# A change to a kernel

A Trainium2 kernel in raw Bass. Each change is traced through the code before it is run; then its result is given, and at the end why.

## The inputs

From the reference program:

~~~python
D_MODEL = 1024
BATCH = 1
SEQ = 512
DEPTH = 1
N_META = 16
HEAD_DIM = 64
SWA_Q_HEADS = D_MODEL // (2 * HEAD_DIM)
SWA_KV_HEADS = max(SWA_Q_HEADS // 4, 1)
SWA_GROUP = SWA_Q_HEADS // SWA_KV_HEADS
FOX_HEADS = D_MODEL // (2 * HEAD_DIM)
SWA_Q_W = SWA_Q_HEADS * HEAD_DIM
SWA_KV_W = SWA_KV_HEADS * HEAD_DIM
FOX_W = FOX_HEADS * HEAD_DIM
D_MIX = SWA_Q_W + FOX_W
OFF_QA = SWA_Q_W
OFF_KA = OFF_QA + SWA_KV_W
OFF_VA = OFF_KA + SWA_KV_W
OFF_QB = OFF_VA + FOX_W
OFF_KB = OFF_QB + FOX_W
OFF_VB = OFF_KB + FOX_W
D_PROJ = OFF_VB + FOX_HEADS
WINDOW = 128
BLOCK = 128
N_BUCKETS = 32
MAX_DISTANCE = 128
D_FF = -(-8 * D_MODEL // (3 * 256)) * 256
EPS = 1e-6
NEG_INF = -1e30
CHUNK = 64
A_HEADS = 8
A_DK = 128
A_DV = 128
A_QK = A_HEADS * A_DK
A_V = A_HEADS * A_DV
CONV_W = 4
CONV_CH = 2 * A_QK + A_V
B_HEADS = 8
B_DK = 128
B_DV = 128
B_K = B_HEADS * B_DK
B_V = B_HEADS * B_DV
IN_SPLITS = (A_QK, A_QK, A_V, A_HEADS, A_HEADS, A_V, B_K, B_V, B_K, B_V, D_MODEL, D_MODEL)
def setup_inputs(seed=0):
    out = dict(first_inputs(seed))
    for name, value in second_inputs(seed + 1).items():
        if name != "x":
            out[name + "_2"] = value
    return out
def setup_inputs(seed=0):
    import zlib
    import numpy as np
    out = dict(_drawn_inputs(seed))
    spreads = {}
    factors = {'sinks': 8.0,
     'norm1_2': 4.811,
     'a_onorm_2': 19.729,
     'b_lower_bound_2': 31.036,
     'b_onorm_2': 64.0,
     'norm2_2': 30.224,
     'final_norm_2': 8.08}
    for name, (base, spread) in spreads.items():
        noise = np.random.default_rng([zlib.crc32(name.encode()), seed]).standard_normal(out[name].shape)
        drawn = base * np.exp(spread * noise) if base else spread * noise
        out[name] = jnp.asarray(drawn.astype(out[name].dtype))
    for name, factor in factors.items():
        out[name] = (out[name] * factor).astype(out[name].dtype)
    return out
~~~

## The kernel

This version passes the check below. Parts that the changes do not touch are left out, as marked.

~~~python
from contextlib import ExitStack
import numpy as np
import concourse.bass as bass
from concourse import mybir
F32 = mybir.dt.float32
F32R = mybir.dt.float32r
I32 = mybir.dt.int32
U32 = mybir.dt.uint32
ALU = mybir.AluOpType
ACT = mybir.ActivationFunctionType
AX = mybir.AxisListType.X
P = 128
D = 1024
DT = D // P
META = 16
SEQ = 512
L = META + SEQ
HL = L // 2
TT = SEQ // P
# ... lines 20 to 32 left out
PH = 8
TOPK = 16
NKEYS = 128
NEXP = NKEYS * NKEYS
PAIRS = PH * TOPK
UV = 8
PARTS = 4
PART = PAIRS // PARTS
NPARTS = TT * PARTS
# ... lines 42 to 49 left out
TILE = {"toeplitz": 0}
_at = 1
for _name, _n in STREAM:
    TILE[_name] = _at
# ... lines 54 to 78 left out
def build(nc, xT, weights, params, consts, placing, toeplitz, sinks, keys, final_norm, experts, out):
    with ExitStack() as ctx:
        def sb(name, shape, dt=F32):
            return ctx.enter_context(nc.sbuf_tensor(name, shape, dt))
        def sem(name):
            return ctx.enter_context(nc.semaphore(name))
# ... lines 85 to 87 left out
        ps = ctx.enter_context(nc.psum_tensor("ps", [P, 8, 512], F32))
# ... lines 89 to 111 left out
        arena = sb("arena", [P, 8 * DT * SEQ])
# ... lines 113 to 120 left out
        def param(name):
            a, b = PARAM[name]
            return par[:, a:b]
        ident, ones, causal = const("ident"), const("ones"), const("causal")
        level_mask = const("level").rearrange("p (l i) -> p l i", i=P)
        sel = const("sel").rearrange("p (h i) -> p h i", i=P)
        conv_w = param("conv").rearrange("p (t j) -> p t j", j=4)
        w_f = param("w_f").rearrange("p (k h) -> p k h", h=H)
        w_beta = param("w_beta").rearrange("p (k h) -> p k h", h=H)
        w_alpha = param("w_alpha").rearrange("p (k h) -> p k h", h=H)
# ... lines 131 to 140 left out
        B = [at * slot for at in range(9)]
# ... lines 142 to 160 left out
        rstd2 = region(B[4] + slot // 2, SEQ)
# ... lines 162 to 167 left out
        def tokens(n):
            return region(B[n], DT, SEQ)
        def parts(n):
            return slots_r[n][:, :, :]
        def blocks(n):
            return region(B[n], TT, H, P)
        rows = region(B[6], SEQ)
        rowG, rowE = region(B[6] + SEQ, SEQ), region(B[6] + 2 * SEQ, SEQ)
        rowX, rowY = region(B[5], SEQ), region(B[5] + SEQ, SEQ)
        glast = sb("glast", [P, H, NC])
        state = sel
        vnew = sb("vnew", [P, H, P])
        rowT = vnew[:, 0:TT, :]
        wide = vnew[:, 0:7, :].rearrange("p a b -> p (a b)")
        lbound = sb("lbound", [P, 4, H])
        consts_in = sem("consts_in")
        h_moved = sem("h_moved")
        toe_out = sem("toe_out")
        bias_in = sem("bias_in")
        chunk_in = [sem(f"chunk_in{i}") for i in range(RING)]
        chunk_done = sem("chunk_done")
        hi_ready = sem("hi_ready")
        w_ready = sem("w_ready")
        full_ready = sem("full_ready")
        xhi_ready = sem("xhi_ready")
        low_moved = sem("low_moved")
        ff_upper = sem("ff_upper")
        evac = sem("evac")
# ... lines 196 to 222 left out
        s = {name: sem(name) for name in (
# ... lines 224 to 228 left out
            "sc_mm", "sc_taken", "idx_ready", "gate_in", "gate_exp", "tok_mm", "tok_out",
            "dots", "gelu", "diag", "v_used", "y_ready", "y_act", "y_out", "stored")}
        uv_in = [sem(f"uv_in{i}") for i in range(UV)]
        block = ctx.enter_context(nc.Block())
        def meet(eng, n):
            eng.drain().then_inc(phase, 1)
            eng.wait_ge(phase, 3 * n)
        ITEMS = [(tt, kind, hd) for tt in range(TT + 1) for kind in range(2) for hd in range(H)]
        def item(n):
# ... lines 238 to 246 left out
            half, tile = (hd // 4, hd % 4) if kind == 0 else (hd % 2, hd // 2)
            return tt, kind, hd, q0, qn, segs, col, slice(HD * half, HD * half + HD), tile
        uv = region(0, UV, 2 * D)
        at = UV * 2 * D
        sk = region(at, 2 * PH, NKEYS); at += 2 * PH * NKEYS
        qpk = region(at, 2 * PH, SEQ); at += 2 * PH * SEQ
        fin_g = region(at, D); at += D
        diag = region(at, UV, P); at += UV * P
# ... lines 255 to 265 left out
        gates = region(at, TT, PAIRS); at += TT * PAIRS
        assert at <= 8 * slot, at
        h2tok = [ring[:, i, :, :].rearrange("p a b -> p (a b)") for i in range(TT)]
        outb, squares = (w_hi_f[:, i, :, :].rearrange("p a b -> p (a b)") for i in range(2))
        hdot = sb("hdot", [P, UV])
        hgel = sb("hgel", [P, UV])
        gsum = sb("gsum", [P, 2])
        @block.sync
        def _(sp):
# ... lines 275 to 288 left out
            sp.wait_ge(s["stored"], 16 * TT)
        @block.tensor
        def _(pe):
            mm, tr = nc.tensor.matmul, nc.tensor.transpose
# ... lines 293 to 298 left out
            def banks():
                n = count["evac"]
                count["evac"] += 1
                if n >= 3:
                    pe.wait_ge(evac, n - 2)
# ... lines 304 to 308 left out
            def project(tiles, src, width, fresh=False, after=None):
                for n in range(tiles):
                    w = take()
                    b = banks()
                    halves = 2 if width > 512 else 1
                    hw = width // halves
                    for half in range(halves):
                        cs = slice(half * hw, half * hw + hw)
                        for k in range(DT):
                            if fresh and n == 0 and half == 0:
                                count["norm"] += 1
                                pe.wait_ge(norm_ready, count["norm"])
                            last = three(ps[:, b + half, 0:hw], [p[:, k, :] for p in w], [x[:, k, cs] for x in src],
                                         k == 0, k == DT - 1)
                    last.then_inc(chunk_done, 1)
                    if after:
                        after(n)
            def token_major(tiles, src, meta):
                for n in range(tiles):
                    at = count["evac"]
                    count["evac"] += 1
                    pe.wait_ge(evac, at if meta or n == 0 else at - 1)
# ... lines 331 to 341 left out
                pe.wait_ge(evac, count["evac"])
# ... lines 343 to 364 left out
            pe.wait_ge(consts_in, 16 * 5)
# ... lines 366 to 370 left out
            pe.wait_ge(evac, 1)
# ... lines 372 to 383 left out
            pe.wait_ge(bias_in, 16 * (TT + 2))
# ... lines 385 to 393 left out
            def scores(n):
                tt, kind, hd, q0, qn, segs, cols, rws, tile = item(n)
# ... lines 396 to 410 left out
            def turn(n):
                tt, kind, hd, q0, qn, segs, cols, rws, tile = item(n)
# ... lines 413 to 419 left out
            def weigh(n):
                tt, kind, hd, q0, qn, segs, cols, rws, tile = item(n)
# ... lines 422 to 470 left out
            hi2 = n_hi[:, :, META:L]
# ... lines 472 to 500 left out
            for which in range(3):
                src = (rowE, rowG, rows)[which]
                for hd in range(H):
                    if bc >= 4:
                        pe.wait_ge(s["bc_taken"], bc - 3)
                    mm(ps[:, bc % 4, :], sel[0:H, hd, :], src[0:H, :], start=True, stop=True).then_inc(s["bc_ready"], 1)
# ... lines 507 to 585 left out
            for c in range(NC):
# ... lines 587 to 594 left out
                for g in range(2):
# ... lines 596 to 599 left out
                    for j in range(4):
                        hd = 4 * g + j
                        mm(ps[:, 2 + g, j * C:(j + 1) * C], state[:, hd, :], QD[:, hd, c * C:(c + 1) * C],
                           start=True, stop=False)
                        mm(ps[:, 2 + g, j * C:(j + 1) * C], vnew[r, hd, :], AT[r, t, hd, r], start=False, stop=True)
                    for j in range(4):
                        hd = 4 * g + j
                        last = mm(ps[:, 4 + g, j * P:(j + 1) * P], KD[r, t, hd, :], vnew[r, hd, :], start=True, stop=True)
# ... lines 608 to 611 left out
            project(8, (hi2, parts(7)), SEQ, True)
            meet(pe, 15)
            project(8, (parts(3), parts(4)), SEQ)
            project(8, (hi2, parts(7)), SEQ)
            meet(pe, 16)
            project(8, (hi2, parts(7)), SEQ)
            token_major(8 // PAIR, (hi2, parts(7)), False)
            project(8, (hi2, parts(7)), SEQ)
            meet(pe, 17)
            QB, KB, QL, KL = tokens(6), tokens(3), tokens(0), tokens(8)
            for lv in range(len(LEVELS) + 1):
                for half in range(2):
                    u = 2 * lv + half
# ... lines 625 to 627 left out
                    for t in range(TT):
                        n = TT * u + t
                        if n >= 8:
                            pe.wait_ge(s["lev_taken"], n - 7)
                        for j in range(4):
                            hd, cs = 4 * half + j, slice(t * P, (t + 1) * P)
                            last = mm(ps[:, n % 8, j * P:(j + 1) * P], (KL if lv else KB)[:, hd, cs],
# ... lines 635 to 640 left out
            AT2, QE, VI, KD2 = blocks(2), tokens(7), blocks(5), blocks(0)
            for c in range(NC):
                t, r = c // 2, slice(C * (c % 2), C * (c % 2) + C)
                for g in range(2):
# ... lines 645 to 647 left out
                    for j in range(4):
                        hd = 4 * g + j
                        mm(ps[:, 2 + g, j * C:(j + 1) * C], state[:, hd, :], QE[:, hd, c * C:(c + 1) * C],
                           start=True, stop=False)
                        mm(ps[:, 2 + g, j * C:(j + 1) * C], VI[r, t, hd, :], AT2[r, t, hd, r], start=False, stop=True)
                    for j in range(4):
                        hd = 4 * g + j
                        last = mm(ps[:, 4 + g, j * P:(j + 1) * P], KD2[r, t, hd, :], VI[r, t, hd, :], start=True, stop=True)
                    last.then_inc(s["os_ready"], 1)
            meet(pe, 19)
            normr = region(B[4], 8, SEQ)
            head_sums(2)
            meet(pe, 20)
            project(8, (hi2, parts(6)), SEQ, True)
            meet(pe, 21)
            project(8, (parts(5), parts(3)), SEQ)
# ... lines 664 to 690 stand in the diff
                t = n // PARTS
                yb = 2 * (t % 2)
                if n + 2 < NPARTS:
                    key_scores(n + 2)
                if n % PARTS == 0:
                    if t >= 2:
                        pe.wait_ge(s["y_out"], t - 1)
                    for half in range(2):
                        for j in range(3):
                            mm(ps[:, yb + half, :], h_all[:, 4 * half + j, META + t * P:META + (t + 1) * P],
                               wide[:, (3 - j) * P:(7 - j) * P], start=(j == 0), stop=False)
                with pe.Fori(0, PART // UV) as i:
                    for j in range(UV):
                        pe.wait_ge(s["diag"], (i * UV) + (n * PART + j + 1))
                        for half in range(2):
                            last = mm(ps[:, yb + half, :], diag[:, j, :], uv[:, j, D + half * 512:D + half * 512 + 512],
                                      start=False, stop=False)
                        last.then_inc(s["v_used"], 1)
                if n % PARTS == PARTS - 1:
                    for half in range(2):
                        last = mm(ps[:, yb + half, :], h_all[:, 4 * half + 3, META + t * P:META + (t + 1) * P],
                                  wide[:, 0:4 * P], start=False, stop=True)
                    last.then_inc(s["y_ready"], 1)
        @block.scalar
        def _(act):
# ... lines 716 to 721 left out
            def upper(n):
# ... lines 723 to 725 left out
                fn(w_hi[:, n % PAIR], ring[:, n % RING], ACT.Copy).then_inc(hi_ready, 1)
            def tile():
                count["chunk"] += 1
                act.wait_ge(chunk_done, count["chunk"])
                if count["chunk"] + 1 < CHUNKS:
                    upper(count["chunk"] + 1)
            def split(full, hi, wait=True):
                if wait:
                    count["full"] += 1
                    act.wait_ge(full_ready, count["full"])
                fn(hi, full, ACT.Copy).then_inc(xhi_ready, 1)
            def low_parts_back(n):
                act.wait_ge(low_moved, low_parts_moved(n))
                for k in range(DT):
                    fn(parts(n)[:, k, :], tokens(n)[:, k, :], ACT.Copy).then_inc(norm_ready, 1)
            def square(dst, src):
                fn(dst, src, ACT.Square).then_inc(sq_ready, 1)
            def squares_of_h(first):
                for k in range(DT):
                    count["h"] += 1
                    act.wait_ge(h_ready, count["h"])
                    square(n_all[:, k, first:L], h_all[:, k, first:L])
            def inverse_root(width, rstd=rstd):
# ... lines 749 to 752 left out
                link(fn(rstd[:, 0:width].rearrange("p (a b) -> p a b", b=hw), ps[:, 6:6 + halves, 0:hw], ACT.Ln,
                        scale=1.0 / D, bias=small[:, 0:1]))
                fn(rstd[:, 0:width], rstd[:, 0:width], ACT.Exp, scale=-0.5).then_inc(rstd_ready, 1)
            def bank_of(name, n):
                return 2 * ((TILE[name] + n) % 3)
# ... lines 758 to 764 left out
            act.dma_start(con[:, :], consts).then_inc(consts_in, 16)
            act.dma_start(par[:, :], params).then_inc(consts_in, 16)
            act.dma_start(toe_c, toeplitz).then_inc(consts_in, 16)
            act.dma_start(h_all[:, :, :], xT.rearrange("(k p) t -> p k t", p=P)).then_inc(consts_in, 16)
            act.dma_start(sink, sinks.partition_broadcast(P)).then_inc(consts_in, 16)
            act.wait_ge(consts_in, 16 * 5)
# ... lines 771 to 776 left out
            fn(toe_r[0:H, :].rearrange("p (a b) -> p a b", b=512), ps[0:H, 0:2, :], ACT.Copy).then_inc(evac, 1)
            act.wait_ge(evac, 1)
            act.dma_start(scratch.ap(), toe_r[0:H, :]).then_inc(toe_out, 16)
            act.wait_ge(toe_out, 16)
            act.dma_start(bias_wr, bass.AP(scratch, 0, [[1, P], [TOE, H], [1, 2 * WIN]])).then_inc(bias_in, 16)
# ... lines 782 to 790 left out
            fn(f_row[0:H, :].rearrange("p (a b) -> p a b", b=HL), ps[0:H, 6:8, 0:HL], ACT.Identity,
               bias=param("b_forget")[0:H, :]).then_inc(f_act, 1)
# ... lines 793 to 795 left out
            for n in range(13):
                tile()
                fn(view2(qk1[:, n, :]), two("in1", n), ACT.Copy,
                   scale=HD ** -0.5 if n < 4 or 5 <= n < 9 else 1.0).then_inc(evac, 1)
            meet(act, 1)
            for n in range(3):
# ... lines 802 to 805 left out
                fn(v1[:, 1:5, n * 256:n * 256 + w], ps[:, 0:4, 0:w],
                   ACT.Copy).then_inc(evac, 1)
# ... lines 808 to 812 left out
            def exps(n):
                tt, kind, hd, q0, qn, segs, cols, rws, tl = item(n)
# ... lines 815 to 818 left out
                fn(prob[0:qn, n % 4, 0:w], logit[0:qn, n % 2, 0:w], ACT.Exp, bias=small[0:qn, 32 + n % 4:33 + n % 4],
                   accum_out=small[0:qn, 36 + n % 4:37 + n % 4]).then_inc(exp_done, 1)
            def take_turned(n):
                tt, kind, hd, q0, qn, segs, cols, rws, tl = item(n)
# ... lines 823 to 830 left out
            def take_mixed(n):
                tt, kind, hd, q0, qn, segs, cols, rws, tl = item(n)
                act.wait_ge(mixed, n + 1)
                fn(mix1[rws, tl + 4 * kind, q0:q0 + qn], ps[rws, 6 + n % 2, 0:qn], ACT.Copy).then_inc(mixed_taken, 1)
# ... lines 835 to 844 left out
            for n in range(8):
                tile()
                square(view2(y1_squares[:, n, :]), two("out1", n))
                fn(view2(y1[:, n, :]), two("out1", n), ACT.Copy).then_inc(evac, 1)
# ... lines 849 to 855 left out
            def upper_ahead(i, j):
                act.wait_ge(chunk_in[(c0 + j + 2) % RING], (i + ((c0 + j + 2) // RING + 1)) * 16)
                act.wait_ge(chunk_done, i * 4 + (c0 + j + 1))
                fn(w_hi[:, (c0 + j) % PAIR], ring[:, (c0 + j + 2) % RING], ACT.Copy).then_inc(hi_ready, 1)
# ... lines 860 to 867 left out
            for n in range(DT):
# ... lines 869 to 871 left out
                fn(view2(y1[:, n, :]), two("down", n), ACT.Copy).then_inc(evac, 1)
# ... lines 873 to 877 left out
            hi2 = n_hi[:, :, META:L]
# ... lines 879 to 884 left out
            fn(rowX[0:H, :], ps[0:H, 7, :], ACT.Identity, bias=param("dt_bias")[0:H, :]).then_inc(s["row_act"], 1)
# ... lines 886 to 888 left out
            for n in range(25):
                if n < 24:
# ... lines 891 to 893 left out
                    fn(cx[:, n % 2, 3:3 + SEQ], ps[:, bank_of("a_q", n), :], ACT.Copy).then_inc(evac, 1)
# ... lines 895 to 899 left out
            def head_norms(quads, source, scale):
# ... lines 901 to 908 left out
                for q in range(quads):
# ... lines 910 to 912 left out
                    fn(r, r, ACT.Exp, scale=-0.5).then_inc(s["l2_rstd"], 1)
# ... lines 914 to 922 left out
            fn(small[0:H, 4:5], param("a_log")[0:H, :], ACT.Exp).then_inc(s["row_act"], 1)
            act.wait_ge(s["row_dve"], 3)
            fn(rowE[0:H, :], rowG[0:H, :], ACT.Exp)
            fn(rows[64:64 + H, :], rowX[0:H, :], ACT.Exp).then_inc(s["row_act"], 1)
            act.wait_ge(s["rowT_ready"], 1)
            fn(rowT[:, :, :], ps[:, 0, :].rearrange("p (t r) -> p t r", r=P), ACT.Copy).then_inc(s["rowT_taken"], 1)
# ... lines 929 to 933 left out
            for t in range(TT):
                fn(DEC[:, t], DEC[:, t], ACT.Exp).then_inc(s["dec_exp"], 1)
# ... lines 936 to 961 left out
            for g in range(8):
                act.wait_ge(s["tr_ready"], 16 + g + 1)
                fn(quad(X, g), bank(g % 2), ACT.Copy).then_inc(s["tr_taken"], 1)
            for lv in range(1, len(LEVELS)):
                for g in range(8):
# ... lines 967 to 970 left out
                    fn(quad(T1, g), bank(g % 2), ACT.Copy).then_inc(s["inv_t_taken"], 1)
            meet(act, 11)
            U, WT = blocks(5), blocks(1)
            for g in range(8):
                act.wait_ge(s["uw_ready"], g + 1)
                fn(quad(U, g), bank(g % 2), ACT.Copy)
                fn(quad(WT, g), bank(2 + g % 2), ACT.Copy).then_inc(s["uw_taken"], 1)
            meet(act, 12)
            def outputs(OT, done):
                for n in range(2 * NC):
                    c, g = n // 2, n % 2
                    act.wait_ge(s["os_ready"], done + n + 1)
                    fn(OT[:, 4 * g:4 * g + 4, c * C:(c + 1) * C], ps[:, 2 + g, 0:4 * C].rearrange("p (j i) -> p j i", i=C),
                       ACT.Copy).then_inc(s["o_taken"], 1)
            act.dma_start(tokens(7), low_rest.ap()).then_inc(low_moved, 16)
# ... lines 986 to 990 left out
            def gates_of(name, func, full=None, hi=None):
                for n in range(8 + (full is not None)):
                    if n >= 1 and full is not None:
                        act.wait_ge(evac, TILE[name] + n)
                        split(full[:, n - 1, :], hi[:, n - 1, :], False)
# ... lines 996 to 998 left out
                    at = TILE[name] + n
                    if n >= 2:
                        act.wait_ge(evac, at - 1)
                    fn(gtmp[:, at % 2, 0:SEQ], ps[:, bank_of(name, n), :], func).then_inc(gated, 1)
            def copies_of(name, target, func=ACT.Copy):
                for n in range(8):
                    tile()
                    fn(target[:, n, :], ps[:, bank_of(name, n), :], func).then_inc(evac, 1)
            low_parts_back(7)
            gates_of("a_gate", ACT.Silu, OA, parts(3))
            meet(act, 15)
            YA = tokens(0)
# ... lines 1011 to 1013 left out
            FG, BC = tokens(2), tokens(4)
            link(fn(lbound[:, 2, :], lbound[:, 0, :], ACT.Exp))
            fn(lbound[:, 3, :], lbound[:, 1, :], ACT.Exp).then_inc(s["hb_act"], 1)
            gates_of("b_f", ACT.Sigmoid)
            act.wait_ge(evac, TILE["b_i"])
            VI = blocks(5)
            for n in range(8 // PAIR):
                tile()
                tile()
                fn(VI[:, :, PAIR * n:PAIR * n + PAIR, :],
                   ps[:, 4 * (n % 2):4 * (n % 2) + 4, 0:256].rearrange("p t (h m) -> p t h m", m=P), ACT.Copy).then_inc(evac, 1)
            copies_of("b_q", tokens(6), ACT.Silu)
# ... lines 1026 to 1028 left out
            E = tokens(7)
            for u in range(2 * len(LEVELS)):
                act.wait_ge(s["lev_diff"], u + 1)
                Eh = E[:, 4 * (u % 2):4 * (u % 2) + 4, :]
                fn(Eh, Eh, ACT.Exp).then_inc(s["lev_exp"], 1)
            act.wait_ge(s["hb_dve"], 1)
            fn(E, E, ACT.Exp).then_inc(s["lev_exp"], 1)
            KD2 = blocks(0)
            for g in range(8):
                act.wait_ge(s["tr_ready"], 24 + g + 1)
                fn(quad(KD2, g), bank(4 + g % 2), ACT.Copy).then_inc(s["tr_taken"], 1)
            act.wait_ge(s["hb_dve"], 2)
            fn(glast[:, :, :], BC[:, :, C - 1:SEQ:C], ACT.Exp)
            fn(E, BC, ACT.Exp).then_inc(s["lev_exp"], 1)
            meet(act, 18)
            act.dma_start(h_all[:, :, META:L], h_rest.ap()).then_inc(h_moved, 16)
            act.dma_start(tokens(6), low_rest.ap()).then_inc(low_moved, 16)
            OBt = tokens(3)
# ... lines 1047 to 1051 left out
            low_parts_back(6)
            gates_of("b_gate", ACT.Sigmoid, OBt, parts(5))
            meet(act, 21)
            copies_of("branch_b", YA)
            gates_of("g_b", ACT.Sigmoid, tokens(1), parts(2))
            meet(act, 22)
            for n in range(8):
                tile()
                act.wait_ge(evac, TILE["out2"] + n + 1)
                square(n_all[:, n, META:L], h_all[:, n, META:L])
# ... lines 1062 to 1089 stand in the diff
                    for g in range(UV // 2):
                        act.wait_ge(s["dots"], i * (UV // 2) + (PART // 2 * n + g + 1))
                        fn(hgel[:, 2 * g:2 * g + 2], hdot[:, 2 * g:2 * g + 2], ACT.Gelu).then_inc(s["gelu"], 1)
                if n + 2 < NPARTS:
                    gate_exp(n + 2)
                if n % PARTS == PARTS - 1:
                    act.wait_ge(s["y_ready"], t + 1)
                    if t >= 1:
                        act.wait_ge(s["y_out"], t)
                    link(fn(squares, ps[:, 2 * (t % 2):2 * (t % 2) + 2, :].rearrange("p a b -> p (a b)"), ACT.Square,
                            accum_out=small[:, 40:41]))
                    link(fn(small[:, 41:42], small[:, 40:41], ACT.Ln, scale=1.0 / D, bias=small[:, 0:1]))
                    fn(small[:, 42:43], small[:, 41:42], ACT.Exp, scale=-0.5).then_inc(s["y_act"], 1)
        @block.vector
        def _(dve):
# ... lines 1105 to 1114 left out
            def normalise(full, src, gain, width, hi, lo, rstd=rstd):
                count["rstd"] += 1
                dve.wait_ge(rstd_ready, count["rstd"])
                for k in range(DT + 1):
                    if k < DT:
                        v.scalar_tensor_tensor(full[:, k, :], src[:, k, :], gain[:, k:k + 1], rstd[:, 0:width],
                                               ALU.mult, ALU.mult).then_inc(full_ready, 1)
                    if k >= 1:
                        lower(full[:, k - 1, :], hi[:, k - 1, :], lo[:, k - 1, :]).then_inc(norm_ready, 1)
# ... lines 1124 to 1138 left out
            dve.wait_ge(consts_in, 16 * 5)
            normalise(full1, h_all, param("ln_pre_mix"), L, n_hi, low1)
# ... lines 1141 to 1149 left out
            def logits(n):
                tt, kind, hd, q0, qn, segs, cols, rws, tl = item(n)
# ... lines 1152 to 1180 left out
            def probs(n):
                tt, kind, hd, q0, qn, segs, cols, rws, tl = item(n)
# ... lines 1183 to 1216 left out
            hx, hi2 = h_all[:, :, META:L], n_hi[:, :, META:L]
# ... lines 1218 to 1221 left out
            for n in range(24):
                dve.wait_ge(evac, TILE["a_q"] + n + 1)
# ... lines 1224 to 1261 left out
            for hd in range(H):
                dve.wait_ge(s["bc_ready"], bc + 1)
                v.tensor_tensor(QD[:, hd, :], tokens(0)[:, hd, :], ps[:, bc % 4, :], ALU.mult).then_inc(s["bc_taken"], 1)
# ... lines 1265 to 1351 left out
            for n in range(8):
                v.tensor_tensor(OA[:, n, :], OA[:, n, :], gate("a_gate", n), ALU.mult).then_inc(evac, 1)
# ... lines 1354 to 1358 left out
            for n in range(8):
                v.tensor_tensor(MX[:, n, :], YA[:, n, :], gate("g_a", n), ALU.mult).then_inc(evac, 1)
# ... lines 1361 to 1371 left out
            for n in range(8):
                link(v.tensor_scalar(FG[:, n, :], gate("b_f", n), lbound[:, 1, n:n + 1], lbound[:, 0, n:n + 1],
                                     ALU.mult, ALU.add))
                v.tensor_scalar(KB[:, n, :], FG[:, n, :], -1.0, 1.0, ALU.mult, ALU.add).then_inc(evac, 1)
# ... lines 1376 to 1381 left out
            def join(u):
                lv, half = u // 2, u % 2
                mask = (ident.unsqueeze(1).to_broadcast([P, 4, P]) if lv == 0 else masks(lv - 1, 4)).bitcast(I32)
                for t in range(TT):
                    n = TT * u + t
                    dve.wait_ge(s["lev_mm"], n + 1)
                    v.copy_predicated(AT2[:, t, 4 * half:4 * half + 4, :], mask, bank(n % 8)).then_inc(s["lev_taken"], 1)
            def diff(u):
# ... lines 1390 to 1393 left out
                hs = slice(4 * (u % 2), 4 * (u % 2) + 4)
# ... lines 1395 to 1402 left out
            for u in range(2 * len(LEVELS)):
                hs = slice(4 * (u % 2), 4 * (u % 2) + 4)
                dve.wait_ge(s["lev_exp"], u + 1)
                if u >= 2:
                    dve.wait_ge(s["lev_mm"], TT * (u + 1))
# ... lines 1408 to 1434 left out
            OBt = tokens(3)
            head_scale(2, lambda q: OBt[:, 4 * q:4 * q + 4, :], lambda q: param("b_onorm"))
            meet(dve, 20)
            for n in range(8):
                v.tensor_tensor(OBt[:, n, :], OBt[:, n, :], gate("b_gate", n), ALU.mult).then_inc(evac, 1)
                if n >= 1:
                    lower(OBt[:, n - 1, :], parts(5)[:, n - 1, :], parts(3)[:, n - 1, :])
            lower(OBt[:, 7, :], parts(5)[:, 7, :], parts(3)[:, 7, :])
            meet(dve, 21)
            for n in range(8):
                g_ = gate("g_b", n)
                link(v.tensor_tensor(g_, YA[:, n, :], g_, ALU.mult))
                v.tensor_tensor(MX[:, n, :], MX[:, n, :], g_, ALU.add).then_inc(evac, 1)
                if n >= 1:
                    lower(MX[:, n - 1, :], parts(2)[:, n - 1, :], parts(1)[:, n - 1, :])
            lower(MX[:, 7, :], parts(2)[:, 7, :], parts(1)[:, 7, :])
            dve.wait_ge(h_moved, 32)
            meet(dve, 22)
            for n in range(8):
# ... lines 1454 to 1469 stand in the diff
                    v.max_index(top_i[:, j, 0:8], top_v[:, j, 0:8], score[:, j, :])
                last = [v.match_replace(rest[:, j, :], top_v[:, j, 0:8], score[:, j, :], NEGS) for j in lists][-1]
                last.then_inc(s["sc_taken"], 1)
                dve.wait_ge(s["sc_taken"], n + 1)
                link([v.max(top_v[:, j, 8:16], rest[:, j, :]) for j in lists][-1])
                for j in lists:
                    v.max_index(top_i[:, j, 8:16], top_v[:, j, 8:16], rest[:, j, :])
                for p in range(2):
                    last = v.tensor_tensor(pair_sum[:, p, :].rearrange("p (i j) -> p i j", j=TOPK),
# ... lines 1479 to 1484 stand in the diff
                for p in range(2):
                    v.max_index(pos_u[:, p, 0:8], best[:, p, 0:8], pair_sum[:, p, :])
                link([v.match_replace(left[:, p, :], best[:, p, 0:8], pair_sum[:, p, :], NEGS) for p in range(2)][-1])
                link([v.max(best[:, p, 8:16], left[:, p, :]) for p in range(2)][-1])
                for p in range(2):
                    last = v.max_index(pos_u[:, p, 8:16], best[:, p, 8:16], left[:, p, :])
                gt = gates[:, t, cols].rearrange("p (a b) -> p a b", b=TOPK)
                v.tensor_tensor(gt, best, best[:, :, 0:1].to_broadcast([P, 2, TOPK]), ALU.subtract).then_inc(s["gate_in"], 1)
# ... lines 1493 to 1498 left out
                for half in range(2):
                    last = v.tensor_tensor(hit[:, half], pos_f[:, half, :].unsqueeze(2).to_broadcast([P, PART, TOPK]),
                                           it16.unsqueeze(1).to_broadcast([P, PART, TOPK]), ALU.is_equal)
                link(last)
                for half in range(2):
                    for p in range(2):
                        hp = hit[:, half, p * TOPK:(p + 1) * TOPK, :]
                        last = v.tensor_tensor(hp, hp, top_f[:, 2 * p + half, :].unsqueeze(1).to_broadcast([P, TOPK, TOPK]),
                                               ALU.mult)
                link(last)
                dve.wait_ge(s["gate_exp"], n + 1)
                v.tensor_reduce(gsum[:, :], gt, AX, ALU.add)
                link(v.tensor_reduce(e_hl.rearrange("p a b -> p (a b)"), hit.rearrange("p h q k -> p (h q) k"), AX, ALU.add))
                v.reciprocal(gsum[:, :], gsum[:, :])
                link(v.scalar_tensor_tensor(e_hl[:, 0, :], e_hl[:, 0, :], float(NKEYS), e_hl[:, 1, :], ALU.mult, ALU.add))
                v.tensor_copy(idxu[:, t, cols], e_hl[:, 0, :]).then_inc(s["idx_ready"], 1)
                link(v.tensor_tensor(gt, gt, gsum[:, :].unsqueeze(2).to_broadcast([P, 2, TOPK]), ALU.mult))
            def scale_out(t):
                dve.wait_ge(s["y_act"], t + 1)
                if t >= 1:
# ... lines 1519 to 1544 stand in the diff
        @block.gpsimd
        def _(pool):
            g_ = nc.gpsimd
            def lower(n, wait):
                pool.wait_ge(hi_ready, wait)
                g_.tensor_tensor(ring_r[:, n % RING], ring[:, n % RING], w_hi[:, n % PAIR].bitcast(F32), ALU.subtract
                                 ).then_inc(w_ready, 1)
            levels_at = FIRST_OF["b_gate"]
            with pool.Fori(0, levels_at // RING) as i:
# ... lines 1554 to 1557 left out
            E, QL, QB = tokens(7), tokens(0), tokens(6)
            for u in range(2 * len(LEVELS)):
                hs = slice(4 * (u % 2), 4 * (u % 2) + 4)
                pool.wait_ge(s["lev_exp"], u + 1)
                if u >= 2:
                    pool.wait_ge(s["lev_mm"], TT * (u + 1))
                g_.tensor_tensor(QL[:, hs, :], QB[:, hs, :], E[:, hs, :], ALU.mult).then_inc(s["lev_q"], 1)
            rest = levels_at + (-levels_at) % RING
            for n in range(levels_at, rest):
                lower(n, n + 1)
            with pool.Fori(0, (CHUNKS - rest) // RING) as i:
                for j in range(RING):
# ... lines 1570 to 1579 stand in the diff
                g_.indirect_dma_start(uv[:, n % UV, :], None, experts,
                                      bass.IndirectOffsetOnAxis(ap=idxu[:, n // PAIRS, e:e + 1], axis=0)
                                      ).then_inc(uv_in[n % UV], 16)
def shape_constants():
    con = np.zeros((P, CONST_W), np.float32)
    def put(name, value, rows=P):
        a, b = CONST[name]
        con[:rows, a:b] = value.reshape(rows, b - a)
    j, i = np.arange(P)[:, None], np.arange(P)[None, :]
    put("ident", (j == i).astype(np.float32))
# ... lines 1590 to 1599 left out
    placing = np.zeros((P, 7 * P), np.float32)
    placing[:, 3 * P:4 * P] = np.eye(P, dtype=np.float32)
# ... lines 1602 to 1613 left out
    return con, placing, toe
def weight_stream(w_in, w_out, w_gate_up, w_down, w_in2, branch_a, branch_b, w_out2, w_pq):
    def chunks(w, cols=None):
        w = w if cols is None else w[:, cols]
        k, m = w.shape[0] // P, w.shape[1] // P
        return w.reshape(k, P, m, P).transpose(2, 1, 0, 3).reshape(m, P, k * P)
    heads = [4 * half + m for m in range(4) for half in range(2)]
# ... lines 1621 to 1628 left out
    gate_up = np.stack([chunks(w_gate_up[:, :DFF]), chunks(w_gate_up[:, DFF:])], 1).reshape(2 * FT, P, D)
    down = np.zeros((DT, DOWN_CH * DT, P, P), np.float32)
    down[:, :FT] = w_down.reshape(FT, P, DT, P).transpose(2, 0, 1, 3)
    down = down.reshape(DT, DOWN_CH, DT, P, P).transpose(0, 1, 3, 2, 4).reshape(DT * DOWN_CH, P, D)
    a = [0, D, 2 * D, 3 * D, 3 * D + 2 * H]
    g0 = a[4]
    sec = lambda n: chunks(w_in2[:, g0 + n * D:g0 + (n + 1) * D])
    def half_deep(w):
        return w.reshape(PAIR, DT // PAIR, P, -1, 256).transpose(3, 0, 2, 1, 4).reshape(-1, P, D)
    fm, tm = order[:13 * P], order[13 * P:]
    v_cols = np.concatenate([w_in[:, tm], np.zeros((D, 128), np.float32)], 1)
    parts = [chunks(w_in, fm), half_deep(v_cols), chunks(w_out[rows]), gate_up, down,
             chunks(w_in2[:, :3 * D]), sec(0), chunks(branch_a), sec(5),
             sec(1), half_deep(w_in2[:, g0 + 2 * D:g0 + 3 * D]), sec(3), sec(4), chunks(branch_b), sec(6), chunks(w_out2), chunks(w_pq)]
    stream = np.concatenate(parts)
    assert stream.shape == (CHUNKS, P, D)
    return stream
def small_parameters(w):
# ... lines 1647 to 1651 left out
    cols = lambda x: x.reshape(-1, P).T
# ... lines 1653 to 1668 left out
def kernel(**inputs):
# ... lines 1670 to 1672 left out
    con, placing, toe = shape_constants()
# ... lines 1674 to 1692 left out
~~~

## The check

Each version is built for the chip and then run in the instruction-level simulator with its race detector on. The run must end, and the outputs must be finite and agree with the reference within bounds. A version can fail by a data race, a semaphore race, a deadlock, NaN or inf, wrong values, a read of memory that it has not written, or a refusal by the build. The simulator fills memory that was never written with NaN and refuses most reads of bytes that still belong to an earlier tile.

## Change 1, to the kernel above

~~~diff
--- before.py
+++ after.py
@@ -664,27 +664,29 @@
             project(8, (hi2, parts(6)), SEQ)
             meet(pe, 22)
             project(8, (parts(2), parts(1)), SEQ, False, sums_behind(n_all[:, :, META:L]))
-            meet(pe, 23)
-            project(16, (hi2, parts(0)), SEQ, True)
-            meet(pe, 24)
             def key_scores(n):
                 t, part = n // PARTS, n % PARTS
                 if n >= 2:
                     pe.wait_ge(s["sc_taken"], n - 1)
                 for j in range(4):
-                    last = mm(ps[:, 4 + n % 2, j * P:(j + 1) * P], qpk[:, 4 * part + j, t * P:(t + 1) * P],
+                    last = mm(ps[:, 6 + n % 2, j * P:(j + 1) * P], qpk[:, 4 * part + j, t * P:(t + 1) * P],
                               sk[:, 4 * part + j, :], start=True, stop=True)
                 last.then_inc(s["sc_mm"], 1)
+            meet(pe, 23)
+            def first_scores(n):
+                if n in (4, 8):
+                    pe.wait_ge(evac, TILE["pq"] + n)
+                    key_scores(n // 4 - 1)
+            project(16, (hi2, parts(3)), SEQ, True, first_scores)
+            meet(pe, 24)
             def by_tokens(t):
                 if t >= 1:
                     pe.wait_ge(s["tok_out"], 2 * t)
                 for half in range(2):
                     for j in range(4):
-                        last = tr(ps[:, 6 + half, j * P:(j + 1) * P],
-                                  tokens(3)[:, 4 * half + j, t * P:(t + 1) * P], ident)
+                        last = tr(ps[:, 4 + half, j * P:(j + 1) * P],
+                                  tokens(2)[:, 4 * half + j, t * P:(t + 1) * P], ident)
                 last.then_inc(s["tok_mm"], 1)
-            key_scores(0)
-            key_scores(1)
             for t in range(TT):
                 by_tokens(t)
             for n in range(NPARTS):
@@ -1062,28 +1064,28 @@
             act.dma_start(sk, keys.rearrange("p (n k) -> p n k", k=NKEYS)).then_inc(consts_in, 16)
             meet(act, 23)
             inverse_root(SEQ, rstd2)
+            def gate_exp(n):
+                act.wait_ge(s["gate_in"], n + 1)
+                gt = gates[:, n // PARTS, (n % PARTS) * PART:(n % PARTS + 1) * PART]
+                fn(gt, gt, ACT.Exp).then_inc(s["gate_exp"], 1)
             for k in range(DT):
-                split(tokens(3)[:, k, :], hi2[:, k, :])
+                split(tokens(2)[:, k, :], hi2[:, k, :])
             for n in range(16):
                 tile()
                 fn(qpk[:, n, :], ps[:, bank_of("pq", n), :], ACT.Copy).then_inc(evac, 1)
+                if n in (9, 13):
+                    gate_exp((n - 9) // 4)
             act.dma_start(wide, placing).then_inc(consts_in, 16)
             act.wait_ge(consts_in, 16 * 7)
             act.dma_start(fin_g, final_norm.partition_broadcast(P)).then_inc(consts_in, 16)
             act.wait_ge(consts_in, 16 * 8)
             meet(act, 24)
-            def gate_exp(n):
-                act.wait_ge(s["gate_in"], n + 1)
-                gt = gates[:, n // PARTS, (n % PARTS) * PART:(n % PARTS + 1) * PART]
-                fn(gt, gt, ACT.Exp).then_inc(s["gate_exp"], 1)
             def tok_copy(t):
                 act.wait_ge(s["tok_mm"], t + 1)
                 for half in range(2):
-                    fn(h2tok[t][:, half * 512:half * 512 + 512], ps[:, 6 + half, :], ACT.Copy).then_inc(s["tok_out"], 1)
+                    fn(h2tok[t][:, half * 512:half * 512 + 512], ps[:, 4 + half, :], ACT.Copy).then_inc(s["tok_out"], 1)
             for t in range(TT):
                 tok_copy(t)
-            gate_exp(0)
-            gate_exp(1)
             for n in range(NPARTS):
                 t = n // PARTS
                 with act.Fori(0, PART // UV) as i:
@@ -1454,16 +1456,13 @@
                 dve.wait_ge(chunk_done, FIRST_OF["out2"] + n + 1)
                 v.tensor_tensor(hx[:, n, :], hx[:, n, :], ps[:, 2 * ((TILE["out2"] + n) % 3), :], ALU.add).then_inc(evac, 1)
             meet(dve, 23)
-            normalise(tokens(3), hx, param("norm2"), SEQ, hi2, parts(0), rstd2)
-            meet(dve, 24)
+            normalise(tokens(2), hx, param("norm2"), SEQ, hi2, parts(3), rstd2)
             it16 = const("iota16")
             NEGS = -3e38
-            def retrieve(n):
-                t, part = n // PARTS, n % PARTS
-                cols = slice(part * PART, (part + 1) * PART)
+            def best_keys(n):
                 lists = range(4)
                 rest = cand.rearrange("p (n k) -> p n k", n=4)[:, :, 0:NKEYS]
-                score = ps[:, 4 + n % 2, :].rearrange("p (n k) -> p n k", n=4)
+                score = ps[:, 6 + n % 2, :].rearrange("p (n k) -> p n k", n=4)
                 dve.wait_ge(s["sc_mm"], n + 1)
                 link([v.max(top_v[:, j, 0:8], score[:, j, :]) for j in lists][-1])
                 for j in lists:
@@ -1479,6 +1478,9 @@
                                            top_v[:, 2 * p, :].unsqueeze(2).to_broadcast([P, TOPK, TOPK]),
                                            top_v[:, 2 * p + 1, :].unsqueeze(1).to_broadcast([P, TOPK, TOPK]), ALU.add)
                 link(last)
+            def best_pairs(n):
+                t, part = n // PARTS, n % PARTS
+                cols = slice(part * PART, (part + 1) * PART)
                 v.tensor_copy(top_f, top_i)
                 link([v.max(best[:, p, 0:8], pair_sum[:, p, :]) for p in range(2)][-1])
                 left = cand.rearrange("p (n k) -> p n k", n=4)
@@ -1519,26 +1521,30 @@
                     dve.wait_ge(s["stored"], 16 * t)
                 v.scalar_tensor_tensor(outb, ps[:, 2 * (t % 2):2 * (t % 2) + 2, :].rearrange("p a b -> p (a b)"),
                                        small[:, 42:43], fin_g, ALU.mult, ALU.mult).then_inc(s["y_out"], 1)
-            retrieve(0)
-            retrieve(1)
+            for n in range(2):
+                best_keys(n)
+                best_pairs(n)
+            meet(dve, 24)
             for n in range(NPARTS):
                 t, part = n // PARTS, n % PARTS
                 if part == 0:
                     dve.wait_ge(s["tok_out"], 2 * t + 2)
-                with dve.Fori(0, PART // UV) as i:
-                    for g in range(UV // 2):
-                        for sl in (2 * g, 2 * g + 1):
-                            dve.wait_ge(uv_in[sl], (i + (n * (PART // UV) + 1)) * 16)
-                            last = v.scalar_tensor_tensor(uv[:, sl, 0:D], uv[:, sl, 0:D], 1.0, h2tok[t], ALU.mult, ALU.mult,
-                                                          accum_out=hdot[:, sl:sl + 1])
-                        last.then_inc(s["dots"], 1)
-                        dve.wait_ge(s["gelu"], i * (UV // 2) + (PART // 2 * n + g + 1))
-                        for sl in (2 * g, 2 * g + 1):
-                            v.tensor_scalar(diag[:, sl, :], ident, hgel[:, sl:sl + 1],
-                                            gates[:, t, bass.ds(i * UV + (part * PART + sl), 1)], ALU.mult, ALU.mult
-                                            ).then_inc(s["diag"], 1)
-                if n + 2 < NPARTS:
-                    retrieve(n + 2)
+                for loop in range(2):
+                    first = (n * PART + loop * PART // 2) // UV
+                    with dve.Fori(0, PART // UV // 2) as i:
+                        for g in range(UV // 2):
+                            for sl in (2 * g, 2 * g + 1):
+                                dve.wait_ge(uv_in[sl], (i + (first + 1)) * 16)
+                                last = v.scalar_tensor_tensor(uv[:, sl, 0:D], uv[:, sl, 0:D], 1.0, h2tok[t], ALU.mult, ALU.mult,
+                                                              accum_out=hdot[:, sl:sl + 1])
+                            last.then_inc(s["dots"], 1)
+                            dve.wait_ge(s["gelu"], i * (UV // 2) + (UV // 2 * first + g + 1))
+                            for sl in (2 * g, 2 * g + 1):
+                                v.tensor_scalar(diag[:, sl, :], ident, hgel[:, sl:sl + 1],
+                                                gates[:, t, bass.ds(i * UV + (first * UV % PAIRS + sl), 1)], ALU.mult, ALU.mult
+                                                ).then_inc(s["diag"], 1)
+                    if n + 2 < NPARTS:
+                        (best_keys, best_pairs)[loop](n + 2)
                 if part == 0 and t >= 1:
                     scale_out(t - 1)
             scale_out(TT - 1)
@@ -1570,10 +1576,11 @@
                     lower(j, i * RING + (rest + j + 1))
             for n in range(CHUNKS - CHUNKS % RING, CHUNKS):
                 lower(n, n + 1)
-            pool.wait_ge(s["tok_mm"], TT)
             for n in range(TT * PAIRS):
                 if n % PART == 0:
                     pool.wait_ge(s["idx_ready"], n // PART + 1)
+                if n == UV // 2:
+                    pool.wait_ge(s["tok_mm"], TT)
                 if n >= UV:
                     pool.wait_ge(s["v_used"], n - UV + 1)
                 e = n % PAIRS
~~~

### Trace

1. Hunks, in the diff's order.
- PE: `key_scores` moves from PSUM banks 4/5 to 6/7. Its calls for n = 0 and 1 move inside the `pq` projection, through `first_scores`. The low source becomes `parts(3)`. `by_tokens` moves to banks 4/5 and reads `tokens(2)`.
- ACT: `split` reads `tokens(2)`. `gate_exp(0)` and `gate_exp(1)` move behind tiles 9 and 13, before meet 24. `tok_copy` reads banks 4/5.
- DVE: `normalise` writes `tokens(2)` and `parts(3)`. `retrieve` splits into `best_keys` and `best_pairs`, and rounds 0 and 1 run before meet 24.
- DVE: one `Fori` of 4 trips becomes two of 2 trips, with `first` as base.
- Pool: the `tok_mm` wait moves from before the gathers to n = 4.

2. Banks during `pq`. ACT reads `bank_of("pq", n)`, that is 0, 2 or 4, and width 512 gives one bank per tile. Do score banks 6 and 7 meet the norm sums there? `inverse_root(SEQ, rstd2)` reads `ps[:, 6:6 + halves, ...]` after meet 23. `key_scores(0)` waits `evac >= TILE["pq"] + 4`, and the ACT copies of tiles 0..3 stand behind that read on ACT's FIFO queue. This closes. `by_tokens` uses banks 4/5 after meet 24, when every `pq` copy has drained. The output banks are 0..3, so they stay disjoint.

3. `qpk` readiness. Tile m's copy brings evac to `TILE["pq"] + m + 1`. At n = 4 the wait covers tiles 0..3, and part 0 reads `qpk` 0..3. At n = 8 it covers tiles 0..7, and part 1 reads 4..7. Both are t = 0. The counts fit exactly.

4. `sk` readiness. `key_scores` has a second operand, `sk[:, 4 * part + j, :]`. Who writes it, and what tells PE that it has landed?
- The writer is `act.dma_start(sk, ...).then_inc(consts_in, 16)`, issued by ACT just before `meet(act, 23)`. Five transfers already incremented `consts_in`, so this one brings it to 96.
- PE's printed wait on that semaphore is `pe.wait_ge(consts_in, 16 * 5)`, near the start, met long before this DMA.
- ACT's wait that covers it is `act.wait_ge(consts_in, 16 * 7)`, after all 16 `pq` tiles and after the `wide` DMA. Formerly `key_scores(0)` stood behind `meet(pe, 24)`, which that ACT wait precedes.
- Now `key_scores(0)` runs after tile 4 of `pq`, before meet 24.

5. Does another edge order it? `meet` does `eng.drain().then_inc(phase, 1)`. A drain waits for the engine to go idle. The Trainium skill's DMA page says that the ordering available is the completion semaphore at its full increment, so meet 23 orders only the issue of the transfer. The evac wait traces to ACT's copies of tiles 0..3. Between the DMA and those copies ACT runs `inverse_root`, `split` (on `full_ready`), `tile` (on `chunk_done`) and the copies. The body lines of `inverse_root`, `upper`, `take` and `three` are partly left out, but nothing printed there concerns `consts_in`, and the `evac` and `norm_ready` producers do not depend on the keys. DVE's printed `consts_in` wait is also at 16*5. No printed edge leads from the landing of `sk` to the matmul, however much time usually lies between them. The question stays open as a real unordered write and read.

6. Arena overlap. A slot is 8*512 = 4096 floats. `uv` is 8*2048 = 16384 floats, slots 0..3. `sk` is 16384..18432 and `qpk` starts at 18432, which is also `rstd2`. Can the copy of tile 0 overwrite `rstd2` early? PE's first tile waits on all eight `norm_ready` steps, each behind its `full` operation that reads `rstd2`. That closes.

7. Early gathers. Pool entries 0..3 write `uv[:, 0..3]`, floats 0..8191, slots 0 and 1. `tokens(2)` and `parts(3)` lie in slots 2 and 3. The last printed readers of `parts(1)` are the `out2` matmuls, drained at meet 23. `idx_ready` comes from DVE after meet 23. Entry 4 writes from float 8192, slot 2, and it waits `tok_mm >= TT`, which follows the transposes and all `pq` matmuls. ACT's splits of `tokens(2)` precede meet 24 as well. This holds.

8. Deadlock before meet 24. After tile 9 ACT waits `gate_in >= 1`; DVE needs `sc_mm >= 1`, from PE after tile 4, which needs only the evacuation of tiles 0..3. After tile 13 ACT waits `gate_in >= 2`; `sc_mm` 2 comes after tile 8 with evacuations through tile 7. DVE's `best_pairs` waits `gate_exp >= n + 1`, given by those ACT calls. No cycle appears.

9. DVE loops. `first` = 4n + 2*loop.
- n = 0: first is 0, then 2. The `uv_in` waits are 16, 32, then 48, 64, and the gelu bases are 0 and 8.
- n = 7: first is 28 and 30. Columns start at 224 % 128 = 96 and 240 % 128 = 112, so part 3 of t = 1 is correct.
- n = 15: first is 60 and 62, the last `uv_in` wait is 64*16, and the gelu base 248 plus a last 8 gives 256, equal to ACT's 16*15 + 16.

10. Steady state. PE's `key_scores(n + 2)` waits `sc_taken >= n + 1`, given by `best_keys(n)`, so a score bank is free before reuse. `best_keys(n + 2)` precedes `best_pairs(n + 2)`, and only loop two lies between them, which touches `uv`, `hdot`, `diag` and reads `gates`. ACT reaches `gate_exp(n + 2)` after both half loops' gelus, and DVE waits for it after them. The scratch addresses of lines 255 to 265 are left out, so overlap there cannot be judged.

11. Weighing. Banks, query tiles, gathers and counters close. The remaining fault is the `sk` read: `key_scores(0)`, then `key_scores(1)`, reads SBUF that the keys DMA writes, with its only printed covering wait on ACT behind the projection. The missing edge is present on every schedule, so the race detector should report it even if the bytes arrived early. Stale bytes would be a timing-dependent consequence of the same fault. The forecast is a data race between the ACT-queue DMA into `sk` and the first score matmul on TensorE.

Verdict before the run: it fails with a data race (chance of passing: 8 in 100).

### Result

The version failed with a data race.

~~~text
RaceCondition: Single-core race (core 0)
READ(arena) without proper synchronization with prior op WRITE(arena) that updates consts_in to 96, but this READ only waited on consts_in >= 80. The prior op is SDMA packets on HWDGE queue of Activation (qActDynamicHW) engines 0,1,2,3,4,5,6,7,8,9,10,11,12,13,14,15 (#17 on engine 0).
Prior Instruction I-12557 : ACT DMACopy out=[dt.float32@arena_set+16384:[[32768, 128], [1, 2048]]] in=[dt.float32@in_keys_set:[[2048, 128], [1, 2048]]] queue=qActDynamicHW mode=Copy oob_is_err=True cce_op=AluOpType.bypass single_packet=False ant_dge_precooked=True  update:S[consts_in]+=16
Current Instruction I-8995 :  PE Matmult wait:S[evac]>=137 out=[dt.float32@ps_set+3072:[[4096, 128], [1, 128]]] in=[dt.float32@arena_set+16384:[[32768, 128], [1, 128]], dt.float32@arena_set+18432:[[32768, 128], [1, 128]]] start_tensor_calc=True stop_tensor_calc=True tile_size=(128, 128) tile_position=(0, 0) 
~~~

## Trying a fix

Steps 4 and 5 found this: the Activation-queue DMA raising consts_in to 96 writes sk at arena+16384, while the PE matmul after evac >= 137 has only consts_in >= 80. PE needs 16 * 6 before its scores. The wide and fin_g readers stay behind meet 24.

~~~diff
--- before.py
+++ after.py
@@ -677,4 +677,5 @@
                 if n in (4, 8):
                     pe.wait_ge(evac, TILE["pq"] + n)
+                    pe.wait_ge(consts_in, 16 * 6)
                     key_scores(n // 4 - 1)
             project(16, (hi2, parts(3)), SEQ, True, first_scores)
~~~

The wait for 96 counts the five earlier transfers and the keys, so the scores follow the landed sk. The increment to 112 comes from the wide DMA, issued after the copy of tile 15, whose matmuls follow both waits on PE; it cannot race. No deadlock arises, since the keys DMA is issued before meet 23. The remaining risk is an overlap of the unprinted scratch regions, now used before meet 24. Chance of passing: 85 in 100.

The patched version passed the check.

The pass confirms that a wait for 96 on PE orders the keys' landing before the early scores, and that the later rise to 112 does not disturb it. The patch cures the fault; it has not been run on a chip. PE now holds the later `pq` tiles until the keys have landed. The same wait at n = 8 is already met and adds no order. The scratch overlap raised nothing, but no run tested it alone.

## Why change 1 failed

The rule that decides the case is the one on the Trainium skill's DMA page: the ordering an author has is the completion semaphore at its full increment. Before the change, ACT's `act.wait_ge(consts_in, 16 * 7)` stood before `meet(act, 24)`, and both score calls stood after `meet(pe, 24)`.

By that page a chip has no ordering here either, so the scores can read what the bytes of `sk` held before the keys landed. How often that would happen is not known; the failing version was not run on a chip.

The trace in hindsight. The forecast was right, by the true cause. Steps 4 and 5 decided it, and they hold. The result settles step 5's open question about an unseen edge. The patched version keeps the new banks, early gathers and split loops, so the simulator raised nothing on steps 2, 7, 8, 9 and 10, including the scratch overlap that step 10 left to unprinted lines.

To carry over. When a consumer is moved ahead of a barrier, list every operand of it and check, for each one that a DMA fills, that its own engine still waits for the full completion count of that DMA, itself or through a semaphore or a barrier that another engine raises or enters after such a wait; for a DMA on the Activation queue, a barrier made of engine drains that only follows the issue does not do that.
